# A change to a kernel

A Trainium2 kernel in raw Bass. Each change is traced through the code before it is run; then its result is given, and at the end why.

## The inputs

From the reference program:

~~~python
D_MODEL = 1024
BATCH = 1
SEQ = 256
DEPTH = 2
GRID_W = 64
CTX_LEN = 256
N_MIXERS = 4
Q_BLOCK = 128
ROPE_BASE = 10000.0
EPS = 1e-6
ADA_CHUNKS = 6
RET_HEADS = 4
RET_DK = D_MODEL // RET_HEADS
RET_DV = 2 * RET_DK
RET_CHUNK = 128
DIFF_HEADS = 8
DIFF_DH = D_MODEL // (2 * DIFF_HEADS)
DIFF_DV = 2 * DIFF_DH
NA_HEADS = 16
NA_DH = D_MODEL // NA_HEADS
NA_WIN_H = 8
NA_WIN_W = 16
MLA_HEADS = 16
MLA_Q_RANK = 256
MLA_KV_RANK = 128
MLA_NOPE = 64
MLA_ROPE = 32
MLA_V = 64
MLA_QK = MLA_NOPE + MLA_ROPE
FFN_HIDDEN = -(-8 * D_MODEL // (3 * 256)) * 256
CHUNK = 64
D_FF = 4096
LN_EPS = 1e-5
NORM_EPS = 1e-6
H_A = 4
DK_A = 128
DV_A = 128
CONV_K = 4
A_QK = H_A * DK_A
A_V = H_A * DV_A
H_B = 4
D_B = 128
B_PREV = 8
REL_CLIP = 128
B_W = H_B * D_B
H_C = 8
HKV_C = 2
G_C = H_C // HKV_C
D_C = 64
WINDOW = 128
C_PREV = WINDOW // CHUNK
C_Q = H_C * D_C
C_KV = HKV_C * D_C
N_BRANCH = 3
IN_SPLITS = (A_QK, A_QK, A_V, H_A, H_A, A_V, B_W, B_W, B_W, C_Q, C_KV, C_KV)
D_IN = sum(IN_SPLITS)
def setup_inputs(seed=0):
    out = dict(first_inputs(seed))
    for name, value in second_inputs(seed + 1).items():
        if name != "x":
            out[name + "_2"] = value
    return out
def setup_inputs(seed=0):
    import zlib
    import numpy as np
    out = dict(_drawn_inputs(seed))
    spreads = {}
    factors = {'ret_norm_g': 8.0,
     'diff_q_norm_g': 8.0,
     'diff_k_norm_g': 8.0,
     'diff_lambda': 8.0,
     'diff_subln_g': 25.116,
     'b_in_2': 8.0,
     'a_log_2': 4.779,
     'gdn_norm_g_2': 44.279,
     'rel_bias_2': 29.55,
     'sinks_2': 30.62,
     'b_gate_2': 8.0}
    for name, (base, spread) in spreads.items():
        noise = np.random.default_rng([zlib.crc32(name.encode()), seed]).standard_normal(out[name].shape)
        drawn = base * np.exp(spread * noise) if base else spread * noise
        out[name] = jnp.asarray(drawn.astype(out[name].dtype))
    for name, factor in factors.items():
        out[name] = (out[name] * factor).astype(out[name].dtype)
    return out
~~~

## The kernel

This version passes the check below. Parts that the changes do not touch are left out, as marked.

~~~python
import math
from contextlib import ExitStack
import numpy as np
import concourse.bass as bass
from concourse import mybir
F32 = mybir.dt.float32
F32R = mybir.dt.float32r
ALU = mybir.AluOpType
ACT = mybir.ActivationFunctionType
AX = mybir.AxisListType.X
P = 128
D = 1024
DC = D // P
T = 256
TT = 2 * T
CTX, LAT = slice(0, T), slice(T, TT)
# ... lines 17 to 25 left out
RAW, SPLIT = 4, 2
# ... lines 27 to 42 left out
    for name, tiles, groups in phases:
# ... lines 44 to 55 left out
def build(nc, ws, xt, col1, row1, col2, row2, relb, cst, ret_cst, ret_dist, c64, crow, aw, lnrow, out):
    KB = 1024
    base = -(-nc.sbuf_base // 64) * 64
    def at(name, shape, kb, dtype=F32):
        return nc.alloc_sbuf_tensor_at(name, shape, dtype, offset=base + int(kb * KB) // 32 * 32)
    raw = at("raw", [P, RAW, 16, P], 0)
# ... lines 62 to 71 stand in the diff
    bandC = at("bandC", [P, 3 * P], 93)
    cs = at("cs", [P, 6, P], 96)
# ... lines 74 to 81 left out
    lgam = at("lgam", [P, 8], 103.2)
    lam = at("lam", [P, 4], 103.3)
    small = at("small", [P, 16], 103.4)
    softx = at("softx", [P, 2, 16], 103.5)
    rr = at("rr", [P, TT], 104)
    ada_row = at("ada_row", [4, 2, T], 104)
    AR = 106
# ... lines 89 to 104 left out
    y_lo = at("y_lo", [P, 16, TT], AR, F32R)
    gs = at("gs", [P, 2, TT], AR + 84)
    gp = at("gp", [P, 2, TT], AR + 88)
    hid_hi = at("hid_hi", [P, FFN_B, TT], AR, F32R)
    hid_lo = at("hid_lo", [P, FFN_B, TT], AR + 44, F32R)
    fs = at("fs", [P, 2, TT], AR + 88)
    c_rows = at("c_rows", [P, 2, D], AR + 101)
    aT = at("aT", [P, 2, D], AR + 92)
    x_tok = at("x_tok", [P, 2, D], AR + 101.5)
    ln_rows = [at("ln1_rows", [P, 2, D], AR), at("ln2_rows", [P, 2, D], AR + 64)]
    rowsum = at("rowsum", [P, 2, 2], 103.65)
# ... lines 116 to 130 left out
    d_hi = at("d_hi", [P, DC, T], AR + 84, F32R)
    d_lo = at("d_lo", [P, DC, T], AR + 92, F32R)
# ... lines 133 to 140 stand in the diff
    CV = at("CV", [P, 12, T], AR + 48)
    za = at("za", [P, 4, T], AR + 60)
# ... lines 143 to 183 left out
    m_hi = at("m_hi", [P, DC, T], AR + 76, F32R)
    m_lo = at("m_lo", [P, DC, T], AR + 84, F32R)
    with ExitStack() as ctx:
        ps = ctx.enter_context(nc.psum_tensor("ps", [P, 8, 512], F32))
        def sem(name):
            return ctx.enter_context(nc.semaphore(name))
        raw_full = [sem(f"raw_full{s}") for s in range(RAW)]
        (hi_done, lo_done, tile_used, sums_taken, mod_ready, tables_in, params_in, layer_used,
# ... lines 192 to 201 stand in the diff
            "ho_turned", "ho_copied", "ada_taken"))
        (lam_dot, lam_exp, qk_ready, qk_sq, qk_sums, qk_sums_taken, qk_std, drot_ready, drot_taken,
         s_ready, s_max, s_exp, s_prob, s_turned, s_copied, so_ready, so_taken, so_sq, so_sum, so_var,
         so_std) = map(sem, (
            "lam_dot", "lam_exp", "qk_ready", "qk_sq", "qk_sums", "qk_sums_taken", "qk_std", "drot_ready", "drot_taken", "s_ready", "s_max", "s_exp", "s_prob", "s_turned", "s_copied", "so_ready",
            "so_taken", "so_sq", "so_sum", "so_var", "so_std"))
        (kswap_ready, kswap_taken, conv_silu, n_sq, n_sum, n_var, n_std,
         b_s, b_max, b_exp, b_prob, b_turned, b_copied, b_o, b_taken, bias_ready) = map(sem, (
# ... lines 210 to 212 left out
        (g_mid, g_lin, g_exp, g_ln, g_rate, gd_ready, gd_sums, gd_taken, gd_exp, gd_turned,
         gd_diff, gd_decay, gd_kk, inv_ready, inv_p, inv_pc, inv_done, inv_next, uw_ready,
         uw_taken, sc_w, sc_v, sc_s, sc_next, go_sq, go_sum, go_var, go_std, out_done) = map(sem, (
# ... lines 216 to 219 left out
        waits_passed, ada_turned, cond_ready, cols_in, tables_ready, consts_in = map(sem, ("waits_passed", "ada_turned", "cond_ready", "cols_in", "tables_ready", "consts_in"))
        go_copied, block_ready = map(sem, ("go_copied", "block_ready"))
        (kc_in, za_in, conv_qk, conv_v, ba_in, ba_twice, gates_ready, k_taken, v_turned, v_taken) = map(sem, (
            "kc_in", "za_in", "conv_qk", "conv_v", "ba_in", "ba_twice", "gates_ready", "k_taken", "v_turned",
            "v_taken"))
        uu_ready = sem("uu_ready")
        half_done = sem("half_done")
        part_done, x_ready, hi_half, first_hi, sq_added = map(sem, (
            "part_done", "x_ready", "hi_half", "first_hi", "sq_added"))
        y_part, mu_ready, rstd_ready, z_ready, part_mu, s0_ready, z_turned, x_turned, x_copied, rows_in, m_ready = map(sem, (
# ... lines 230 to 242 stand in the diff
            count = total - first if count is None else count
            turns = count // per
            done = 0
            if turns > 1:
                with eng.Fori(0, turns) as i:
                    for u in range(per):
                        body(i, u, n0 + first + u, i * (per // 4) + layer * (NL // 4))
                done = turns * per
            for u in range(done, count):
                body(0, u, n0 + first + u, layer * (NL // 4))
# ... lines 253 to 255 left out
        FFN_IN_ADA = [2, 1] * 11
        FFN_OUT_ADA = [2, 2, 2, 2, 2, 2, 2, 1, 0, 0, 0]
# ... lines 258 to 262 left out
        def group(phase, layer, g):
            return layer * GL + g + PH[phase][1]
        def raw_slot(s):
            return s % RAW
        def pair(phase, g):
# ... lines 268 to 273 stand in the diff
            g += PH[phase][1]
            return 2 * (g % 2) + g // 2 % 2
        @block.sync
        def _(sp):
# ... lines 278 to 286 left out
            sp.wait_ge(block_ready, DC * (NORMS + 1))
            sp.dma_start(out, X[:, :, LAT]).then_inc(out_done, 16)
            sp.wait_ge(out_done, 16)
        @block.gpsimd
        def _(pool):
            pool.dma_start(cs[:], cst[:, 0:768].rearrange("p (a b) -> p a b", b=P)).then_inc(consts_in, 16)
            pool.dma_start(lgam[:], row1[:, 0:8]).then_inc(logit_in, 16)
            pool.wait_ge(tile_used, ADA_FIRST - 1 + SPLIT)
            pool.dma_start(c_rows[:], crow.rearrange("p (a b) -> p a b", b=D)).then_inc(c_rows_in, 16)
            pool.dma_start(dist[:], ret_dist).then_inc(dist_in, 16)
            pool.dma_start(rope_r[:], ret_cst).then_inc(tables_in, 16)
            pool.wait_ge(sums_taken, group("ffn_out0", 0, 2) + 2)
# ... lines 299 to 328 left out
        def _(pe):
            mm = nc.tensor.matmul
            def pass_wait():
                pe.sem_inc(waits_passed)
# ... lines 333 to 340 left out
            def wait_tile(s, turn):
                pe.wait_ge(lo_done, turn * 4 + s + 1)
            def wide(phase, layer, rhs_hi, rhs_lo, width, first=0, count=None, ring=False, blocks=None, early=None):
                if width == T and not ring:
                    pe.wait_ge(sums_taken, group(phase, layer, first + 2))
                    pass_wait()
                def body(i, u, s, turn):
                    wait_tile(s, turn)
                    ahead = 1 if width == TT else -1
                    pe.wait_ge(sums_taken, group(phase, layer, i * 4 + first + u + ahead))
                    b = pair(phase, first + u) if width == TT else bank(phase, first + u)
                    o = [ps[:, b + mi, 0:TT] if width == TT else ps[:, b, mi * T:(mi + 1) * T] for mi in range(2)]
                    if blocks is not None and first + u == 0:
                        for c in range(DC):
                            pe.wait_ge(block_ready, blocks + c + 1)
                            pass_wait()
                            for mi in range(2):
                                ins = product(o[mi], mi * DC + c, s, rhs_hi[:, c, :], rhs_lo[:, c, :],
                                              c == 0 and (mi == 0 or width == TT),
                                              c == DC - 1 and (mi == 1 or width == TT))
                    else:
                        for mi in range(2):
                            if mi and early is not None:
                                early(first + u)
                            for c in range(DC):
# ... lines 366 to 371 stand in the diff
                    pe.wait_ge(sums_taken, group(phase, layer, i * 4 + first + u + (1 if nblk == 4 else -1)))
                    b = pair(phase, first + u) if nblk == 4 else bank(phase, first + u)
                    for kb in range(nblk):
                        o = ps[:, b + kb // 2, (kb % 2) * T:(kb % 2 + 1) * T].rearrange("p (a b) -> p a b", b=P)
                        for c in range(DC):
                            tok = slice(kb * P, kb * P + P)
                            ins = product_rows(o, slice(c, 16, DC), s, x_hi[:, c, tok], x_lo[:, c, tok],
                                               c == 0, c == DC - 1)
                    ins.then_inc(tile_used, 1)
                    if after is not None:
                        after(u)
                tiles(phase, layer, pe, body, first, count, per=4 if after is None else 16)
            def deep(phase, layer, rhs_hi, rhs_lo, width, parts, complete, early=None):
                def body(i, u, s, turn):
                    wait_tile(s, turn)
                    q = u % parts
                    if q == 0:
                        pe.wait_ge(sums_taken, group(phase, layer, u // parts + 1))
                    if u == parts - 1:
                        pe.wait_ge(operand_ready, complete)
                        pass_wait()
                    b = pair(phase, u // parts)
                    for mi in range(2):
                        if mi and early is not None:
                            early(u)
                        for c in range(DC):
                            ins = product(ps[:, b + mi, 0:width], mi * DC + c, s, rhs_hi[:, q * DC + c, :],
                                          rhs_lo[:, q * DC + c, :], q == 0 and c == 0, q == parts - 1 and c == DC - 1)
                    ins.then_inc(tile_used, 1)
                tiles(phase, layer, pe, body, per=4 * parts)
            def ffn_out(phase, cols, number, after=None):
                width = cols.stop - cols.start
                pe.wait_ge(sums_taken, group(phase, 0, 2))
                def body(first):
                    def run(i, u, s, turn):
                        wait_tile(s, turn)
                        for ci in range(2):
                            blk = bass.ds(i * 8 + 2 * (u + first) + ci, 1)
                            for m in range(DC):
                                ins = product(ps[:, m, 0:width], ci * DC + m, s, hid_hi[:, blk, cols], hid_lo[:, blk, cols],
                                              first == 0 and ci == 0, False)
                        ins.then_inc(tile_used, 1)
                    return run
# ... lines 415 to 427 left out
            def squares(q, cols, some, sq, bank_=5):
                width = cols.stop - cols.start
                for c in some:
                    pe.wait_ge(sq_ready, q * DC + c + 1)
                    pass_wait()
                    ins = mm(ps[:, bank_, 0:width], ones, sq[:, c, 0:width], start=c == 0, stop=c == DC - 1)
                if c == DC - 1:
                    ins.then_inc(square_sum, 1)
            def added_squares(q, width, sq, number):
# ... lines 437 to 443 stand in the diff
                    ready(u)
                    if u < total - 1:
                        order = [(ci, tb, cg) for ci in range(2) for tb in range(2) for cg in range(2)]
                    else:
# ... lines 448 to 454 stand in the diff
                        if u == total - 1 and ci == 1 and (tb, cg) != (1, 1):
                            ins.then_inc(y_part, 1)
                    ins.then_inc(tile_used, 1)
                tiles(phase, layer, pe, body, per=16)
# ... lines 459 to 473 stand in the diff
                for c in range(DC):
                    nc.tensor.transpose(ps[:, 4 + 2 * (c % 2), (c // 2) * P:(c // 2 + 1) * P], x_tok[:, 0, c * P:c * P + P], ident)
                for c in (0, 2, 4, 6, 1, 3, 5, 7):
                    if c < 2:
                        pe.wait_ge(z_ready, n * 3 + 2 + c)
                        pass_wait()
# ... lines 480 to 497 left out
            def ada_rows_raw(t, bank_):
                pe.wait_ge(raw_full[raw_slot(t)], 16 * (t // RAW + 1))
# ... lines 500 to 533 left out
            def ret_scores(h, part):
# ... lines 535 to 538 left out
                for kb in range(3 * part, 3 * part + 3):
                    own, cols = (kb, LAT) if kb < 4 else (kb - 4, CTX)
# ... lines 541 to 775 left out
            for t in (2, 3):
# ... lines 777 to 780 left out
                        ins = product(ps[:, t, mi * T:(mi + 1) * T], mi * DC + c, s, d_hi[:, c, :], d_lo[:, c, :],
                                      c == 0, c == DC - 1)
# ... lines 783 to 805 stand in the diff
                have(2)
                wide("w_in", layer, l_hi, l_lo, T, 4, 8, ring=True)
                values("w_in", layer, l_hi, l_lo, 2, 12, 2)
                wide("w_in", layer, l_hi, l_lo, T, 14, 2, ring=True)
                def key_value(i, u, s, turn):
                    wait_tile(s, turn)
                    pe.wait_ge(sums_taken, group("w_in", layer, 15))
# ... lines 813 to 822 left out
                def rates(i, u, s, turn):
                    wait_tile(s, turn)
                    pe.wait_ge(sums_taken, group("w_in", layer, 16))
# ... lines 826 to 1038 left out
                pass_wait()
# ... lines 1040 to 1043 left out
                def branch(i, u, s, turn):
                    wait_tile(s, turn)
                    for half in range(2):
                        g = 2 * (u + 4) + half
                        pe.wait_ge(sums_taken, group("w_br", layer, g + 1))
# ... lines 1049 to 1054 left out
                have(3)
                tiles("w_br", layer, pe, branch, 4, 2)
# ... lines 1057 to 1067 stand in the diff
        def _(act):
            fn = nc.scalar.activation
            def split_hi(s, turn):
                act.wait_ge(raw_full[raw_slot(s)], turn * 16 + 16 * (s // 4 + 1))
                act.wait_ge(tile_used, turn * 4 + s + 1)
                nc.scalar.copy(w_hi[:, s % SPLIT], raw[:, raw_slot(s)]).then_inc(hi_done, 1)
# ... lines 1074 to 1081 left out
            def next_hi(q, s, turn, half):
                if half == 0:
                    act.wait_ge(raw_full[raw_slot(s)], turn * 16 + 16 * (s // 4 + 1))
# ... lines 1085 to 1087 left out
            def squares(q, cols, some, sq):
                for c in some:
                    fn(sq[:, c, 0:cols.stop - cols.start], X[:, c, cols], ACT.Square).then_inc(sq_ready, 1)
            def scales(q, cols, gains, hi, sq=None):
                for c in range(DC):
                    act.wait_ge(scaled, q * DC + c + 1)
# ... lines 1094 to 1110 left out
            def layer_norm(n, phase, layer, j):
# ... lines 1112 to 1134 left out
                def high(c):
                    if c % 2 == 0:
                        act.wait_ge(x_even, n * 3 + c // 2)
                    nc.scalar.copy(l_hi[:, c, :], X[:, c, LAT]).then_inc(normed, 1)
# ... lines 1139 to 1150 left out
            def ada_gains(layer, which, parts):
                def of(c):
                    return [(part, (mod[:, layer, 8 * (which + 1) + c, j:j + 1], mod[:, layer, 8 * which + c, j:j + 1]))
                            for part, j in parts]
# ... lines 1155 to 1170 stand in the diff
               ).then_inc(silu_c_ready, 1)
            def ada_hi(t, used, count):
                act.wait_ge(raw_full[raw_slot(t)], 16 * (t // RAW + 1))
                if used:
                    act.wait_ge(tile_used, used + SPLIT)
                nc.scalar.copy(w_hi[:, t % SPLIT], raw[:, raw_slot(t)]).then_inc(hi_done, count)
# ... lines 1177 to 1180 left out
            for c in range(DC):
                fn(SQ[:, c, :], X[:, c, :], ACT.Square).then_inc(sq_ready, 1)
            ada_hi(4, 3, 1)
            ada_hi(5, 4, 1)
            act.wait_ge(square_sum, 1)
            fn(root0[:], ps[:, 5, :], ACT.Ln, scale=1.0 / D, bias=eps_col[:, 0:1])
            act.drain()
            fn(root0[:], root0[:], ACT.Exp, scale=-0.5).then_inc(std_ready, 1)
            ada_hi(7, 6, 2)
            ada_hi(8, 5, 1)
            act.wait_ge(mod_scaled, 1)
            act.wait_ge(mod_ready, ADA_FIRST)
            for c in range(DC):
                act.wait_ge(scaled, c + 1)
# ... lines 1195 to 1198 left out
                else:
                    act.drain()
                    nc.scalar.copy(h_hi[:, c, :], SQ[:, c, :]).then_inc(normed, 2)
# ... lines 1202 to 1204 left out
            def next_aT(many):
                for _ in range(many):
                    n = next(aT_count)
                    if n >= 2:
                        act.wait_ge(aT_used, n - 1)
                    act.dma_start(aT[:, n % 2], aw[n]).then_inc(aT_full[n % 2], 16)
            act.wait_ge(c_rows_in, 16)
# ... lines 1212 to 1221 stand in the diff
                    next_aT(plan[u + 1])
                return body
            def ret_decays(i, u, s, turn):
                split_hi(s + SPLIT, turn)
                next_aT(RET_QKV_ADA[u + 1] if u else 0)
                h = u // 2
                if u == 1:
                    act.wait_ge(lgam_ready, 1)
                    act.wait_ge(dist_in, 16)
                if u % 2 == 1:
                    if h:
                        act.wait_ge(decays_ready, h)
                    for d in range(2):
                        fn(expd[:, d], dist[:, d], ACT.Exp, scale=lgam[:, 4 * d + h:4 * d + h + 1]
                           ).then_inc(decays_exp, 1)
# ... lines 1237 to 1363 left out
            act.wait_ge(sums_taken, group("diff_out", 0, 3) + 2)
            squares(3, LAT, range(6), SQ_LAT)
            last = PH["diff_out"][0] + 3 + SPLIT
            next_hi(3, last, 0, 0)
            act.wait_ge(sums_taken, group("diff_out", 0, 4) + 2)
            squares(3, LAT, range(6, DC), SQ_LAT)
            next_hi(3, last, 0, 1)
# ... lines 1371 to 1387 stand in the diff
                act.wait_ge(params_in, layer * 48 + 48)
                layer_norm(layer * 3, "ff1_out", layer, 0)
                def in_split(i, u, s, turn):
                    if u == 15:
                        n = s + SPLIT
                        act.wait_ge(raw_full[raw_slot(n)], turn * 16 + 16 * (n // 4 + 1))
                        act.wait_ge(tile_used, turn * 4 + n + 1)
                        nc.scalar.copy(w_hi[:, n % SPLIT, 0:DC, 0:8], raw[:, raw_slot(n), 0:DC, 0:8]).then_inc(hi_done, 1)
                    else:
                        split_hi(s + SPLIT, turn)
                    if u == 9:
                        act.wait_ge(za_in, layer + 1)
                        fn(za[:], za[:], ACT.Silu).then_inc(za_ready, 1)
# ... lines 1401 to 1405 left out
                    elif u == 16:
                        act.wait_ge(conv_v, layer + 1)
                        fn(CV[:, 8:12], CV[:, 8:12], ACT.Silu).then_inc(conv_silu, 1)
# ... lines 1409 to 1413 left out
                def gate_out(k, function):
# ... lines 1415 to 1418 left out
                    for mi in range(2):
                        blk = (2 * k + 8 + mi) % 24
# ... lines 1421 to 1438 left out
                for r in range(8):
                    act.wait_ge(b_max, layer * 8 + r + 1)
                    sx = sxb[:, r % 2]
                    for qb, own in ((0, slice(0, P)), (1, slice(P, 3 * P))):
                        for a in range(1 if r < 4 else 2):
                            n = 2 * qb + a
                            t = TT2[:, r % 2, a, own]
                            ins = fn(t, t, ACT.Exp, bias=sx[:, 4 + n:5 + n], scale=1.0 if r < 4 else 0.125,
                                     accum_out=sx[:, 8 + n:9 + n])
# ... lines 1448 to 1469 left out
                fn(gsuf[:], gsuf[:], ACT.Exp).then_inc(gd_exp, 1)
# ... lines 1471 to 1473 left out
                fn(DT[:], DT[:], ACT.Exp).then_inc(gd_decay, 1)
# ... lines 1475 to 1491 left out
                only_split("w_br", layer, 4)
# ... lines 1493 to 1499 stand in the diff
                layer_norm(layer * 3 + 2, "ff2_out", layer, 2)
        @block.vector
        def _(dve):
            tt, ts, stt, copy = (nc.vector.tensor_tensor, nc.vector.tensor_scalar, nc.vector.scalar_tensor_tensor,
                                 nc.vector.tensor_copy)
            def split_lo(s, turn):
                dve.wait_ge(hi_done, turn * 4 + s + 1)
                tt(w_lo[:, raw_slot(s)], raw[:, raw_slot(s)], w_hi[:, s % SPLIT].bitcast(F32), ALU.subtract
                   ).then_inc(lo_done, 1)
            aT_count = iter(range(len(ADA_HALVES)))
            def ada_halves(many):
                for _ in range(many):
# ... lines 1512 to 1518 left out
                    stt(aT[:, n % 2], aT[:, n % 2], 1.0, c_rows[:, 1], ALU.mult, ALU.mult,
                        accum_out=mod[:, l, b, 1:2]).then_inc(aT_used, 1)
# ... lines 1521 to 1529 left out
            def each(phase, layer, take, first=0, count=None, per=4, split_first=False, ada=None):
                def body(i, u, s, turn):
                    if split_first:
                        split_lo(s + SPLIT, turn)
                    dve.wait_ge(tile_used, turn * 4 + s + 1 + SPLIT)
                    take(i, u)
                    if not split_first:
                        split_lo(s + SPLIT, turn)
                    if ada is not None:
                        ada_halves(ada[u])
                tiles(phase, layer, dve, body, first, count, per if ada is None else 32)
            def halves(hi, lo, src):
                copy(hi, src)
                dve.drain()
                return tt(lo, src, hi.bitcast(F32), ALU.subtract)
            def next_lo(q, s, half, own=None, own_hi=None):
# ... lines 1546 to 1549 left out
                own, own_hi = (raw_slot(s), s % SPLIT) if own is None else (own, own_hi)
# ... lines 1551 to 1554 left out
            def lo_part(q, c, lo, hi, v):
                dve.wait_ge(normed, q * DC + c + 1)
                tt(lo[:, c, :], v, hi[:, c, :].bitcast(F32), ALU.subtract).then_inc(block_ready, 1)
            def norm(q, cols, hi, lo, sq, then=None):
                width = cols.stop - cols.start
                dve.wait_ge(std_ready, q + 1)
                for c in range(DC + 2):
                    if c < DC:
                        tt(sq[:, c, 0:width], X[:, c, cols], rr[:, 0:width], ALU.mult).then_inc(scaled, 1)
# ... lines 1564 to 1566 left out
                copy(small[:, 15:16], small[:, 14:15]).then_inc(operand_ready, 1)
            def add_squares(q, width, sq):
                dve.wait_ge(sq_ready, q * DC + 6)
                tt(sq[:, 0:2, 0:width], sq[:, 0:2, 0:width], sq[:, 2:4, 0:width], ALU.add)
                dve.drain()
                tt(sq[:, 0:2, 0:width], sq[:, 0:2, 0:width], sq[:, 4:6, 0:width], ALU.add)
                dve.drain()
                tt(sq[:, 0, 0:width], sq[:, 0, 0:width], sq[:, 1, 0:width], ALU.add).then_inc(sq_added, 1)
            def layer_norm(n, phase, layer, j, factor):
# ... lines 1576 to 1582 stand in the diff
                    ts(negmu[:, tb:tb + 1], rowsum[:, tb, 0:1], rowsum[:, tb, 1:2], -1.0 / D, ALU.add, ALU.mult
                       ).then_inc(mu_ready, 1)
                def weights_lo(s, count, half):
                    next_lo(3 + 2 * n + count, s + turn * 4, half, raw_slot(s), s % SPLIT)
# ... lines 1587 to 1596 left out
                ts(lnt[:, 0:1], rowsum[:, 1, 0:1], -2.0 / D, None, ALU.mult).then_inc(part_mu, 1)
# ... lines 1598 to 1602 left out
                ts(x_tok[:, 0], x_tok[:, 0], negmu[:, 0:1], inv_std[:, 0:1], ALU.add, ALU.mult).then_inc(z_ready, 1)
# ... lines 1604 to 1645 left out
                copy(small[:, 15:16], small[:, 14:15]).then_inc(operand_ready, 1)
            def own_rows(j, layer, tb):
                if tb == 0:
                    dve.wait_ge(rows_in, layer * 32 + 16 * j + 16)
                x = x_tok[:, tb]
                tt(x, x, ln_rows[j][:, 0], ALU.mult)
                dve.drain()
# ... lines 1653 to 1669 stand in the diff
            dve.sem_inc(sums_taken, 2)
            dve.sem_inc(layer_used, 1)
            nc.vector.memset(small[:], 0.0)
# ... lines 1673 to 1678 left out
            halves(cond4[:, :, 0:2], cond4[:, :, 2:4], silu_c[:]).then_inc(cond_ready, 1)
# ... lines 1680 to 1689 left out
            def one_more(*chunks):
# ... lines 1691 to 1693 left out
                ins.then_inc(mod_scaled, 1)
# ... lines 1695 to 1708 left out
            for t in range(ADA_FIRST):
# ... lines 1710 to 1722 left out
                elif t == 6:
                    dve.wait_ge(x_in, 16)
                    dve.wait_ge(std_ready, 1)
# ... lines 1726 to 1735 left out
            for c in range(2, DC):
                first_parts(c)
                if c == 5:
                    split_lo(ADA_FIRST + 1, 0)
            dve.drain()
# ... lines 1741 to 1750 stand in the diff
            dve.drain()
            tt(rr[:, 8:16], rr[:, 8:16], small[:, 0:8], ALU.mult)
            dve.drain()
            tt(small[:, 8:16], small[:, 8:16], rr[:, 8:16], ALU.mult)
            dve.drain()
            stt(lgam[:], lgam[:], 0.0, small[:, 8:16], ALU.min, ALU.subtract).then_inc(lgam_ready, 1)
            def take_qk(i, u):
                b = pair("ret_qkv", u)
                copy(QK[:, bass.ds(i * 8 + 2 * u, 2), :], ps[:, b:b + 2, :]).then_inc(sums_taken, 1)
            def make_decays(h):
                dve.wait_ge(dist_in, 16)
                dve.wait_ge(decays_exp, 2 * h + 2)
                tt(expd[:, :, 2:4], expd[:, :, 2:4], dist[:, 2:4, 2:4], ALU.mult)
                dve.drain()
                tt(DM[:, h], expd[:, 0], expd[:, 1], ALU.add).then_inc(decays_ready, 1)
# ... lines 1766 to 1813 left out
            def take_g(i, u):
                dve.wait_ge(silu_ready, i * 4 + u + 1)
                for mi in range(2):
                    blk = i * 8 + 2 * u + mi
                    own = i * 4 + 2 * (u // 2) + 8 * (u % 2) + mi
# ... lines 1819 to 2002 left out
            each("diff_out", 0, take_diff_out, 0, 3, per=8)
# ... lines 2004 to 2006 left out
            take_diff_out(0, 3)
# ... lines 2008 to 2014 stand in the diff
            ffn_out("ffn_out1", 1, 1, lat)
            for c in range(5, DC):
                first_lo(c)
            split_lo(PH["ffn_out1"][0] + 10 + SPLIT, 0)
            dve.drain()
            copy(small[:, 15:16], small[:, 14:15]).then_inc(operand_ready, 1)
            for layer in range(LAYERS2):
# ... lines 2022 to 2028 stand in the diff
                def conv_step(st):
                    for tap in (0, 1) if st % 2 == 0 else (2, 3):
                        for blk in (st - st % 2, st - st % 2 + 1):
                            w = cols2[:, C_CONV + tap * 12 + blk:C_CONV + tap * 12 + blk + 1]
                            x = QKVp[:, blk, tap:tap + T]
# ... lines 2034 to 2118 left out
                def soft_max(r):
# ... lines 2120 to 2135 left out
                    else:
                        top, low, far = (sx[:, i:i + 4].rearrange("p (q h) -> p q h", h=2) for i in (0, 4, 16))
# ... lines 2138 to 2164 left out
                def two_rates():
                    dve.wait_ge(ba_twice, layer + 1)
                    for hp, half in enumerate(HALVES):
                        own = ps[half, 3, 0:32].rearrange("p (n h) -> p h n", h=8)
# ... lines 2169 to 2351 left out
                halves(o_hi[:, 0:4, :], o_lo[:, 0:4, :], oA[:]).then_inc(operand_ready, 1)
# ... lines 2353 to 2355 left out
                def last_branch(i, u):
# ... lines 2357 to 2365 left out
                    if u == 1:
                        dve.drain()
                        copy(small[:, 15:16], small[:, 14:15]).then_inc(operand_ready, 1)
                tiles("w_br", layer, dve, lambda i, u, s, turn: (last_branch(i, u), split_lo(s + SPLIT, turn)), 4, 2)
                tiles("w_out", layer, dve, lambda i, u, s, turn: split_lo(s + SPLIT, turn), 0, 2)
                layer_norm(layer * 3 + 1, "w_out", layer, 1, 1.0 / ALPHA)
# ... lines 2372 to 2379 stand in the diff
def blocks1024(w):
    return w.reshape(8, P, -1, 2, P).transpose(2, 1, 3, 0, 4).reshape(-1, P, 16, P)
# ... lines 2382 to 2444 left out
def kernel(**inp):
# ... lines 2446 to 2449 left out
    ada = blocks1024(a["ada_w"][0])
# ... lines 2451 to 2460 left out
    for l in range(LAYERS2):
        for k in ("1", "2"):
            if k == "2":
                w = a["w_in_2"][l]
                small = np.zeros((D, 2 * P), f32)
# ... lines 2466 to 2517 left out
~~~

## The check

Each version is built for the chip and then run in the instruction-level simulator with its race detector on. The run must end, and the outputs must be finite and agree with the reference within bounds. A version can fail by a data race, a semaphore race, a deadlock, NaN or inf, wrong values, a read of memory that it has not written, or a refusal by the build. The simulator fills memory that was never written with NaN and refuses most reads of bytes that still belong to an earlier tile.

## Change 1, to the kernel above

~~~diff
--- before.py
+++ after.py
@@ -62,10 +62,9 @@
     w_lo = at("w_lo", [P, RAW, 16, P], 0, F32R)
     w_hi = at("w_hi", [P, SPLIT, 16, P], 32, F32R)
     X = at("X", [P, DC, TT], 48)
-    h_hi = at("h_hi", [P, DC, TT], 64, F32R)
-    h_lo = at("h_lo", [P, DC, TT], 80, F32R)
-    l_hi = at("l_hi", [P, DC, T], 64, F32R)
-    l_lo = at("l_lo", [P, DC, T], 72, F32R)
+    h_both = at("h_both", [P, 2, DC, TT], 64, F32R)
+    l_both = at("l_both", [P, 2, DC, T], 64, F32R)
+    h_hi, h_lo, l_hi, l_lo = h_both[:, 0], h_both[:, 1], l_both[:, 0], l_both[:, 1]
     relB = at("relB", [P, 4, 3 * P], 80)
     rows2 = at("rows2", [P, NROW2], 88)
     bandB = at("bandB", [P, 3 * P], 91)
@@ -133,8 +132,8 @@
     lamv = at("lamv", [P, 4, 64], AR + 100)
     fh_hi = at("fh_hi", [P, FF_B, T], AR, F32R)
     fh_lo = at("fh_lo", [P, FF_B, T], AR + 32, F32R)
-    gs2 = at("gs2", [P, 2, T], AR + 88)
-    gp2 = at("gp2", [P, 2, T], AR + 92)
+    ag = at("ag", [P, 2, 2, T], AR + 88)
+    low_part = at("low_part", [P, 2, 2, T], AR + 92)
     gate = at("gate", [P, 24, T], AR)
     o_hi = at("o_hi", [P, 12, T], AR + 24, F32R)
     o_lo = at("o_lo", [P, 12, T], AR + 36, F32R)
@@ -192,10 +191,10 @@
          x_in, silu_c_ready, operand_ready, silu_ready) = map(sem, (
             "hi_done", "lo_done", "tile_used", "sums_taken", "mod_ready", "tables_in", "params_in",
             "layer_used", "x_in", "silu_c_ready", "operand_ready", "silu_ready"))
-        (sq_ready, square_sum, std_ready, scaled, normed, lgam_exp, lgam_one,
-         lgam_ln, decays_exp, decays_ready, lgam_ready) = map(sem, (
+        (sq_ready, square_sum, std_ready, scaled, normed, lgam_linear, lgam_curve,
+         decays_exp, decays_ready, lgam_ready) = map(sem, (
             "sq_ready", "square_sum", "std_ready", "scaled", "normed",
-            "lgam_exp", "lgam_one", "lgam_ln", "decays_exp", "decays_ready", "lgam_ready"))
+            "lgam_linear", "lgam_curve", "decays_exp", "decays_ready", "lgam_ready"))
         (rot_ready, rot_taken, att_ready, att_decayed, ho_ready, ho_var, ho_std, ho_normed, ho_turned, ho_copied,
          ada_taken) = map(sem, (
             "rot_ready", "rot_taken", "att_ready", "att_decayed", "ho_ready", "ho_var", "ho_std", "ho_normed",
@@ -230,13 +229,14 @@
             "y_part", "mu_ready", "rstd_ready", "z_ready", "part_mu", "s0_ready", "z_turned", "x_turned", "x_copied", "rows_in",
             "m_ready"))
         x_even = sem("x_even")
+        low_ready, halves_added = sem("low_ready"), sem("halves_added")
         shifted = sem("shifted")
         unit_done = sem("unit_done")
         d_ready = sem("d_ready")
         aT_full = [sem(f"aT_full{n}") for n in range(2)]
         aT_used, c_rows_in, c_rows_ready = map(sem, ("aT_used", "c_rows_in", "c_rows_ready"))
-        (logit_in, dist_in, lam_in, band_in, mod_scaled, lgam_abs, za_ready) = map(sem, (
-            "logit_in", "dist_in", "lam_in", "band_in", "mod_scaled", "lgam_abs", "za_ready"))
+        (logit_in, dist_in, lam_in, band_in, mod_scaled, za_ready) = map(sem, (
+            "logit_in", "dist_in", "lam_in", "band_in", "mod_scaled", "za_ready"))
         block = ctx.enter_context(nc.Block())
         def tiles(phase, layer, eng, body, first=0, count=None, per=4):
             n0, _, total = PH[phase]
@@ -268,6 +268,8 @@
             return 2 * ((PH[phase][1] + g) % 2)
         HALVES = [slice(0, 64), slice(64, P)]
         BESIDE_HEADS = [10] * 4 + [14] * 4 + [8] * 2
+        def ring(u):
+            return 2 * (u % 4)
         def low_bank(phase, g):
             return (g + PH[phase][1]) % 2
         def bank(phase, g):
@@ -366,6 +368,23 @@
                                 ins = product(o[mi], mi * DC + c, s, rhs_hi[:, c, :], rhs_lo[:, c, :], c == 0, c == DC - 1)
                     ins.then_inc(tile_used, 1)
                 tiles(phase, layer, pe, body, first, count, per=4 if early is None else 16)
+            def wide_both(phase, layer, rhs, first=0, count=None, blocks=None):
+                def body(i, u, s, turn):
+                    wait_tile(s, turn)
+                    pe.wait_ge(sums_taken, group(phase, layer, i * 4 + first + u - 1))
+                    for n in range(2 * DC):
+                        c, mi = (n // 2, n % 2) if blocks is not None else (n % DC, n // DC)
+                        if blocks is not None and mi == 0:
+                            pe.wait_ge(block_ready, blocks + c + 1)
+                            pass_wait()
+                        o, blk = ps[:, ring(first + u) + mi, :], mi * DC + c
+                        mm(o.rearrange("p (a b) -> p a b", b=T), w_hi[:, s % SPLIT, blk], rhs[:, :, c, :], start=c == 0, stop=False)
+                        ins = mm(o[:, 0:T], w_lo[:, raw_slot(s), blk], rhs[:, 0, c, :], start=False, stop=c == DC - 1)
+                    ins.then_inc(tile_used, 1)
+                if blocks is not None:
+                    pe.wait_ge(sums_taken, group(phase, layer, first + 2))
+                    pass_wait()
+                tiles(phase, layer, pe, body, first, count)
             def values(phase, layer, x_hi, x_lo, nblk, first, count, after=None):
                 def body(i, u, s, turn):
                     wait_tile(s, turn)
@@ -437,7 +456,7 @@
                 pe.wait_ge(sq_added, number)
                 pass_wait()
                 mm(ps[:, 5, 0:width], ones, sq[:, 0, 0:width], start=True, stop=False)
-            def rows_out(phase, layer, x_hi, x_lo, ready):
+            def rows_out(phase, layer, x_hi, x_lo, ready, low):
                 total = PH[phase][2]
                 def body(i, u, s, turn):
                     wait_tile(s, turn)
@@ -448,7 +467,7 @@
                         order = [(ci, tb, cg) for tb in range(2) for cg in range(2) for ci in range(2)]
                     for ci, tb, cg in order:
                         tok = slice(tb * P, tb * P + P)
-                        o = ps[:, 4 + tb + 2 * cg, :].rearrange("p (a b) -> p a b", b=P)
+                        o = ps[:, low + tb + 2 * cg, :].rearrange("p (a b) -> p a b", b=P)
                         k = 2 * u + ci
                         ins = product_rows(o, slice(8 * ci + 4 * cg, 8 * ci + 4 * cg + 4), s, x_hi[:, k, tok], x_lo[:, k, tok],
                                            k == 0, k == 2 * total - 1)
@@ -459,15 +478,12 @@
             def ff_out(phase, in_phase, layer, complete):
                 def ready(u):
                     if u == 0:
-                        pe.wait_ge(x_copied, layer + 1)
-                        pass_wait()
-                    elif u == 14:
                         pe.wait_ge(sums_taken, group(in_phase, layer, 30) + 2)
                         pass_wait()
                     elif u == 15:
                         pe.wait_ge(operand_ready, complete)
                         pass_wait()
-                rows_out(phase, layer, fh_hi, fh_lo, ready)
+                rows_out(phase, layer, fh_hi, fh_lo, ready, 0)
             def turned_norm(n):
                 pe.wait_ge(z_ready, n * 3 + 1)
                 pass_wait()
@@ -783,23 +799,28 @@
                 ins.then_inc(tile_used, 1)
             added_squares(3, T, SQ_LAT, 2)
             squares(3, LAT, range(6, DC), SQ_LAT)
-            wide("ffn_in1", 0, h_hi[:, :, LAT], h_lo[:, :, LAT], T, 0, 4, blocks=3 * DC)
+            wide_both("ffn_in1", 0, h_both[:, :, :, LAT], 0, 1, blocks=3 * DC)
             pe.wait_ge(operand_ready, 7)
-            wide("ffn_in1", 0, h_hi[:, :, LAT], h_lo[:, :, LAT], T, 4, ring=True)
+            wide_both("ffn_in1", 0, h_both[:, :, :, LAT], 1, 1)
+            wide_both("ffn_in1", 0, h_both[:, :, :, LAT], 2)
             pe.wait_ge(operand_ready, 8)
             ffn_out("ffn_out1", slice(0, T), 1)
             for layer in range(LAYERS2):
                 def have(k):
                     pe.wait_ge(operand_ready, layer * 7 + 9 + k)
                     pass_wait()
-                wide("ff1_in", layer, l_hi, l_lo, T, 0, 4, blocks=layer * 3 * DC + 4 * DC)
-                have(0)
+                wide_both("ff1_in", layer, l_both, 0, 1, blocks=layer * 3 * DC + 4 * DC)
                 for tb in range(2):
                     for c in range(DC):
                         tok = slice(T + tb * P, T + tb * P + P)
                         ins = nc.tensor.transpose(ps[:, 4 + 2 * tb + c // 4, (c % 4) * P:(c % 4 + 1) * P], X[:, c, tok], ident)
                 ins.then_inc(x_turned, 1)
-                wide("ff1_in", layer, l_hi, l_lo, T, 4, ring=True)
+                have(0)
+                wide_both("ff1_in", layer, l_both, 1, 1)
+                pe.wait_ge(x_copied, layer + 1)
+                pass_wait()
+                wide_both("ff1_in", layer, l_both, 2, 2)
+                wide_both("ff1_in", layer, l_both, 4)
                 ff_out("ff1_out", "ff1_in", layer, layer * 7 + 10)
                 turned_norm(layer * 3)
                 wide("w_in", layer, l_hi, l_lo, T, 0, 4, blocks=layer * 3 * DC + 5 * DC)
@@ -1057,11 +1078,12 @@
                 def merged(u):
                     pe.wait_ge(m_ready, layer * 4 + u + 1)
                     pass_wait()
-                rows_out("w_out", layer, m_hi, m_lo, merged)
+                rows_out("w_out", layer, m_hi, m_lo, merged, 4)
                 turned_norm(layer * 3 + 1)
-                wide("ff2_in", layer, l_hi, l_lo, T, 0, 4, blocks=layer * 3 * DC + 6 * DC)
+                wide_both("ff2_in", layer, l_both, 0, 1, blocks=layer * 3 * DC + 6 * DC)
                 have(5)
-                wide("ff2_in", layer, l_hi, l_lo, T, 4, ring=True)
+                wide_both("ff2_in", layer, l_both, 1, 3)
+                wide_both("ff2_in", layer, l_both, 4)
                 ff_out("ff2_out", "ff2_in", layer, layer * 7 + 15)
                 turned_norm(layer * 3 + 2)
         @block.scalar
@@ -1155,16 +1177,20 @@
                 return of
             def swiglu(phase, layer, dst, width, number, first=0, count=None):
                 def body(i, u, s, turn):
-                    if width == T:
-                        split_hi(s + SPLIT, turn)
-                    b = pair(phase, u) if width == TT else bank(phase, u)
+                    b = pair(phase, u)
                     act.wait_ge(tile_used, turn * 4 + s + 1 + SPLIT)
                     act.wait_ge(sums_taken, group(phase, layer, i * 4 + first + u + 1))
                     fn(dst[:, u % 2, 0:width], ps[:, b, 0:width], ACT.Silu).then_inc(silu_ready, 1)
-                    if width == TT:
-                        split_hi(s + SPLIT, turn)
-                        next_aT((FFN_IN_ADA + FFN_OUT_ADA)[u + 1])
-                tiles(phase, layer, act, body, first, count, per=4 if width == T else 32)
+                    split_hi(s + SPLIT, turn)
+                    next_aT((FFN_IN_ADA + FFN_OUT_ADA)[u + 1])
+                def body_both(i, u, s, turn):
+                    b, own = ring(first + u), (first + u) % 2
+                    act.wait_ge(tile_used, turn * 4 + s + 1 + SPLIT)
+                    nc.scalar.copy(low_part[:, own], ps[:, b:b + 2, T:TT]).then_inc(low_ready, 1)
+                    split_hi(s + SPLIT, turn)
+                    act.wait_ge(halves_added, layer * 64 + i * 4 + first + u + number - 30 + 1)
+                    fn(ag[:, (first + u) % 2, 0], ag[:, (first + u) % 2, 0], ACT.Silu).then_inc(silu_ready, 1)
+                tiles(phase, layer, act, body if width == TT else body_both, first, count, per=4 if width == T else 32)
             both = [(CTX, 0), (LAT, 1)]
             act.wait_ge(cols_in, 16)
             fn(silu_c[:], cols1[:, C_COND:C_COND + 16].rearrange("p (a b) -> p a b", b=2), ACT.Silu
@@ -1212,10 +1238,10 @@
             fn(c_rows[:], c_rows[:], ACT.Silu).then_inc(c_rows_ready, 1)
             logs_and_exps()
             next_aT(2)
-            act.wait_ge(lgam_abs, 1)
-            fn(small[:, 0:8], small[:, 0:8], ACT.Exp).then_inc(lgam_exp, 1)
-            act.wait_ge(lgam_one, 1)
-            fn(small[:, 8:16], rr[:, 0:8], ACT.Ln).then_inc(lgam_ln, 1)
+            act.wait_ge(lgam_linear, 1)
+            fn(small[:, 0:8], small[:, 0:8], ACT.Exp).then_inc(lgam_curve, 1)
+            act.wait_ge(lgam_linear, 2)
+            fn(small[:, 8:16], rr[:, 0:8], ACT.Ln).then_inc(lgam_curve, 1)
             def split_ada(phase, plan):
                 def body(i, u, s, turn):
                     split_hi(s + SPLIT, turn)
@@ -1371,17 +1397,18 @@
             rms_root(3, T)
             act.wait_ge(mod_scaled, 4)
             scales(3, LAT, ada_gains(1, 3, [(slice(0, T), 1)]), h_hi[:, :, LAT], SQ_LAT)
-            swiglu("ffn_in1", 0, fs, T, 30)
+            swiglu("ffn_in1", 0, None, T, 30)
             only_split("ffn_out1", 0, 0, 10)
             for c in range(DC):
                 act.wait_ge(x_ready, DC + c + 1)
                 nc.scalar.copy(l_hi[:, c, :], X[:, c, LAT]).then_inc(first_hi, 1)
             only_split("ffn_out1", 0, 10, 1)
             for layer in range(LAYERS2):
-                swiglu("ff1_in", layer, gs2, T, 52, 0, 4)
+                swiglu("ff1_in", layer, None, T, 52, 0, 1)
                 act.wait_ge(x_turned, layer + 1)
                 nc.scalar.copy(x_tok[:].rearrange("p a (b c) -> p (a b) c", b=2), ps[:, 4:8, :]).then_inc(x_copied, 1)
-                swiglu("ff1_in", layer, gs2, T, 52, 4)
+                swiglu("ff1_in", layer, None, T, 52, 1, 3)
+                swiglu("ff1_in", layer, None, T, 52, 4)
                 logs_and_exps()
                 only_split("ff1_out", layer, 0, 14, per=16)
                 split_halves("ff1_out", layer)
@@ -1493,7 +1520,7 @@
                 only_split("w_out", layer, 0, 2)
                 split_halves("w_out", layer)
                 layer_norm(layer * 3 + 1, "w_out", layer, 1)
-                swiglu("ff2_in", layer, gs2, T, 84)
+                swiglu("ff2_in", layer, None, T, 84)
                 logs_and_exps()
                 only_split("ff2_out", layer, 0, 14, per=16)
                 split_halves("ff2_out", layer)
@@ -1576,7 +1603,7 @@
                 last, turn = PH[phase][0] + PH[phase][2] - 1, layer * (NL // 4)
                 def add(tb, cg):
                     x = x_tok[:, tb, cg * 512:cg * 512 + 512]
-                    stt(x, ps[:, 4 + tb + 2 * cg, :], factor, x, ALU.mult, ALU.add, accum_out=rowsum[:, tb, cg:cg + 1]
+                    stt(x, ps[:, (4 if phase == "w_out" else 0) + tb + 2 * cg, :], factor, x, ALU.mult, ALU.add, accum_out=rowsum[:, tb, cg:cg + 1]
                         ).then_inc(sums_taken, 1)
                 def mean(tb):
                     dve.drain()
@@ -1653,17 +1680,30 @@
                 tt(x, x, ln_rows[j][:, 1], ALU.add)
             def swiglu(phase, layer, gates, prods, hi, lo, width, number, ada=None, first=0, count=None, after=None):
                 def take(i, u):
-                    b = pair(phase, u) if width == TT else bank(phase, u)
-                    up = ps[:, b + 1, 0:TT] if width == TT else ps[:, b, T:TT]
+                    b = pair(phase, u)
+                    up = ps[:, b + 1, 0:TT]
                     dve.wait_ge(silu_ready, layer * 64 + i * 4 + first + u + number + 1)
                     tt(prods[:, u % 2, 0:width], gates[:, u % 2, 0:width], up, ALU.mult)
                     dve.drain()
                     blk = bass.ds(i * 4 + first + u, 1)
                     halves(hi[:, blk, 0:width], lo[:, blk, 0:width], prods[:, u % 2:u % 2 + 1, 0:width]
                            ).then_inc(sums_taken, 1)
+                def body_both(i, u, s, turn):
+                    b, own = ring(first + u), (first + u) % 2
+                    dve.wait_ge(low_ready, layer * 64 + i * 4 + first + u + number - 30 + 1)
+                    tt(ag[:, own], ps[:, b:b + 2, 0:T], low_part[:, own], ALU.add).then_inc(halves_added, 1)
+                    split_lo(s + SPLIT, turn)
+                    dve.wait_ge(silu_ready, layer * 64 + i * 4 + first + u + number + 1)
+                    tt(ag[:, own, 1], ag[:, own, 0], ag[:, own, 1], ALU.mult)
+                    dve.drain()
+                    blk = bass.ds(i * 4 + first + u, 1)
+                    halves(hi[:, blk, 0:T], lo[:, blk, 0:T], ag[:, own, 1:2]).then_inc(sums_taken, 1)
                     if after is not None:
                         after(u)
-                each(phase, layer, take, first, count, split_first=width == T, ada=ada)
+                if width == TT:
+                    each(phase, layer, take, first, count, ada=ada)
+                else:
+                    tiles(phase, layer, dve, body_both, first, count)
                 if count is None:
                     dve.drain()
                     copy(small[:, 15:16], small[:, 14:15]).then_inc(operand_ready, 1)
@@ -1741,10 +1781,10 @@
             copy(small[:, 15:16], small[:, 14:15]).then_inc(operand_ready, 1)
             dve.drain()
             dve.wait_ge(logit_in, 16)
-            stt(small[:, 0:8], lgam[:], -1.0, lgam[:], ALU.mult, ALU.min).then_inc(lgam_abs, 1)
-            dve.wait_ge(lgam_exp, 1)
-            ts(rr[:, 0:8], small[:, 0:8], 1.0, None, ALU.add).then_inc(lgam_one, 1)
-            dve.wait_ge(lgam_ln, 1)
+            stt(small[:, 0:8], lgam[:], -1.0, lgam[:], ALU.mult, ALU.min).then_inc(lgam_linear, 1)
+            dve.wait_ge(lgam_curve, 1)
+            ts(rr[:, 0:8], small[:, 0:8], 1.0, None, ALU.add).then_inc(lgam_linear, 1)
+            dve.wait_ge(lgam_curve, 2)
             ts(rr[:, 8:16], rr[:, 0:8], -1.0, 1e-30, ALU.add, ALU.max)
             dve.drain()
             nc.vector.reciprocal(rr[:, 8:16], rr[:, 8:16])
@@ -2008,7 +2048,7 @@
             next_lo(3, last + SPLIT, 0)
             next_lo(3, last + SPLIT, 1)
             norm(3, LAT, h_hi[:, :, LAT], h_lo[:, :, LAT], SQ_LAT)
-            swiglu("ffn_in1", 0, fs, fs, hid_hi, hid_lo, T, 30)
+            swiglu("ffn_in1", 0, None, None, hid_hi, hid_lo, T, 30)
             def first_lo(c):
                 dve.wait_ge(first_hi, c + 1)
                 tt(l_lo[:, c, :], X[:, c, LAT], l_hi[:, c, :].bitcast(F32), ALU.subtract).then_inc(block_ready, 1)
@@ -2022,7 +2062,7 @@
                 def ff_out(phase, n, j):
                     tiles(phase, layer, dve, lambda i, u, s, turn: split_lo(s + SPLIT, turn), 0, 14, per=16)
                     layer_norm(layer * 3 + n, phase, layer, j, 0.5 / ALPHA)
-                swiglu("ff1_in", layer, gs2, gp2, fh_hi, fh_lo, T, 52)
+                swiglu("ff1_in", layer, None, None, fh_hi, fh_lo, T, 52)
                 dve.wait_ge(x_copied, layer + 1)
                 dve.wait_ge(params_in, layer * 48 + 48)
                 ff_out("ff1_out", 0, 0)
@@ -2372,8 +2412,8 @@
                 def own_after(u):
                     if u in (1, 3):
                         own_rows(1, layer, u // 2)
-                swiglu("ff2_in", layer, gs2, gp2, fh_hi, fh_lo, T, 84, None, 0, 4, own_after)
-                swiglu("ff2_in", layer, gs2, gp2, fh_hi, fh_lo, T, 84, None, 4)
+                swiglu("ff2_in", layer, None, None, fh_hi, fh_lo, T, 84, None, 0, 4, own_after)
+                swiglu("ff2_in", layer, None, None, fh_hi, fh_lo, T, 84, None, 4)
                 ff_out("ff2_out", 2, 2)
                 dve.drain()
                 copy(small[:, 15:16], small[:, 14:15]).then_inc(layer_used, 1)
~~~

### Trace

1. Hunks in order.
- h_hi/h_lo/l_hi/l_lo become slices of `h_both`, `l_both` at 64 KB.
- gs2/gp2 become `ag` at AR+88 and `low_part` at AR+92.
- lgam semaphores merge into `lgam_linear`, `lgam_curve`.
- `low_ready`, `halves_added` are new.
- `ring(u)` gives a pair of PSUM banks.
- `wide_both` is a new PE body.
- `rows_out` takes `low`: 0 for ff, 4 for w_out. The waits in `ff_out` move.
- PE calls for ffn_in1, ff1_in, ff2_in change, and the transposes and `have(0)` swap places.
- ACT and DVE get `body_both`; layer_norm `add` reads from bank 0 or 4.

2. Addresses. `h_both` is 2*8*512*4 = 32 KB at 64, so half 0 is 64..80 and half 1 is 80..96, as before. `l_both` is 16 KB: 64..72 and 72..80, as before. `ag` is 4*256*4 = 4 KB, AR+88..92; `low_part` is AR+92..96. During ffn_in1, hid ends at AR+88. In the ff phases fh ends at AR+64 and ln2_rows at AR+72; x_tok starts at AR+101.5. d_lo (AR+92..100) and m_lo (AR+84..92) overlap the new buffers. ACT writes `low_part` only after `tile_used` of the new phase's tile, and matmuls complete in program order, so every reader of d_lo or m_lo is done. DVE writes `ag` after `low_ready`, later still. aT (AR+92) shares bytes with d_lo, so its use must end before diff. The left-out tensors and pool loads near AR+90..96 cannot be checked.

3. Arithmetic of `wide_both`. The first mm streams rhs[:, :, c, :], which is [P,2,256] = 512 columns, into one whole bank: w_hi*x_hi in 0:T and w_hi*x_lo in T:TT. The second adds w_lo*x_hi to 0:T. Could `start` clear something live? `start=c == 0` is the first write to that bank for each mi, and mi=0 and 1 own different banks, so interleaving them with `blocks` is safe. The three products match the hi/lo scheme, and 512 fp32 exactly fill a bank.

4. Ring reuse. `sums_taken` starts at 2. Tile g waits for base+g-1, which means base+g-3 groups taken, so phase tile g-4 is taken. Ring pairs repeat every 4: g=0 banks 0,1; g=1 2,3; g=2 4,5; g=3 6,7; g=4 0,1. That matches. The first tiles wait at `group(phase, layer, first + 2)`, which is every earlier phase's group. In loops, first=4 gives ring(4..7) and first=2 gives 4,6,0,2; a turn of four tiles leaves them unchanged. ffn_in1 has 22 tiles: ACT and DVE run five turns, then u=20 and 21 with i=0, rings 0 and 2. PE has tile 20 at first=2, u=2 of the final turn: ring(4)=0. They agree.

5. Semaphore values. `number - 30 + 1`: ffn_in1 gives 1..22, ff1_in 23..54, ff2_in 55..86, and ff1_in of layer 1 starts at 64+23 = 87. They are contiguous, with one increment per tile on one engine. silu_ready keeps its numbering.

6. One tile across ACT and DVE. ACT waits `tile_used`, copies T:TT, increments low_ready, splits, then waits halves_added. DVE waits low_ready, adds, increments halves_added, and splits on hi_done. ACT has issued that split before its halves_added wait, so no cycle forms. Could both engines read one bank at once? DVE reads 0:T only after the ACT copy completed; ACT's next copy is in the next pair. PE rewrites the pair after sums_taken, which follows both reads.

7. Double buffers. low_part[own] at g is rewritten after ACT waited halves_added for g-2 (indeed g-1), so DVE's read is over. DVE's product reads ag[own,1], written by its own earlier add. Is that ordered? The add increments halves_added, ACT waits on it, and DVE waits on the resulting silu_ready: closed. A `dve.drain()` stands before `halves`. ag[own] is rewritten two tiles later: silu_ready ordered ACT's use, and DVE's own last read of it lies before tile g+1's drain.

8. Weight slots. Tile s+2 shares w_hi slot s%2. split_hi still waits for tile_used turn*4+(s+2)+1, meaning tile s done. DVE dropped its own tile_used wait, but low_ready and hi_done both follow ACT's.

9. Transposes before `have(0)`. They write banks 4..7 after tile 0, whose opening wait freed all earlier groups; tile 0 sits in 0,1. They read X[:, c, LAT]. Is X ready without operand_ready? Tile 0 waited block_ready for all eight c. In layer 0, DVE's `first_lo` subtracts from X after first_hi, itself after x_ready. In layer 1 normed comes from a copy that read X, so X was written. Tile 1 uses 2,3; tiles 2 and 3 use 4..7 only after the `x_copied` wait. ACT reaches that copy after tile 0 alone, needing nothing from tile 2. No cycle.

10. ff_out in banks 0..3. `ready(0)` waits group 30 + 2 = base+32, so tiles 0..29 are taken. Tile 28 held 0,1 and tile 29 held 2,3: both free. Tiles 30,31 are in 4..7, untouched by ff_out. Operand blocks for u=0..14 are 0..29, covered; u=15 (30, 31) waits operand_ready. The removed x_copied wait now stands before tile 2.

11. layer_norm adds read from bank 0 for ff and 4 for w_out, matching `rows_out`. turned_norm transposes into 4..7 after z_ready, past DVE's tile 31. The next phase's first tile waits for all groups, the four adds included. For ff2_in, tile 2 in banks 4,5 follows all block_ready values, so the transposed values have been copied out. Bank 5's squares before ffn_in1 were read before std_ready, hence before block_ready.

12. lgam chain: linear 1, curve 1, linear 2, curve 2, strictly alternating between DVE and ACT. No wait can be met early.

13. Legality. The add has one PSUM input and one SBUF input; ACT reads two banks in one instruction, as `QK` and `x_tok` copies do; shapes are [P,2,256] throughout. `after` fires at u=1,3 in the unrolled four tiles. FF1 and FF2 calls with count None signal operand_ready once, as before.

14. Weighing. No fault follows from the printed lines. The riskiest new access is ff_out writing banks 0..3 while tiles 30,31 are pending; `group(in_phase, layer, 30) + 2` at u=0 closes it. The residual risk is unseen tenants of AR+90..92 and AR+94..96. The forecast is a pass.

Verdict before the run: it passes the check (chance of passing: 84 in 100).

### Result

The version passed the check. It also gave the right result on a Trainium2 chip.

## Why change 1 passed

A near version read memory that it had not written, or went out of bounds:

~~~text
RuntimeError: Attempt to read data for sbuf tensor h_both_96 (id: 53) accessed memory that's potentially conflicting with
  - h_hi_53 (line 60, 
~~~

From that version to this one:

~~~diff
--- before.py
+++ after.py
@@ -63,8 +63,7 @@
     w_hi = at("w_hi", [P, SPLIT, 16, P], 32, F32R)
     X = at("X", [P, DC, TT], 48)
-    h_hi = at("h_hi", [P, DC, TT], 64, F32R)
-    h_lo = at("h_lo", [P, DC, TT], 80, F32R)
-    l_hi = at("l_hi", [P, DC, T], 64, F32R)
-    l_lo = at("l_lo", [P, DC, T], 72, F32R)
+    h_both = at("h_both", [P, 2, DC, TT], 64, F32R)
+    l_both = at("l_both", [P, 2, DC, T], 64, F32R)
+    h_hi, h_lo, l_hi, l_lo = h_both[:, 0], h_both[:, 1], l_both[:, 0], l_both[:, 1]
     relB = at("relB", [P, 4, 3 * P], 80)
     rows2 = at("rows2", [P, NROW2], 88)
@@ -108,6 +107,4 @@
     hid_hi = at("hid_hi", [P, FFN_B, TT], AR, F32R)
     hid_lo = at("hid_lo", [P, FFN_B, TT], AR + 44, F32R)
-    h_both = at("h_both", [P, 2, DC, TT], 64, F32R)
-    l_both = at("l_both", [P, 2, DC, T], 64, F32R)
     fs = at("fs", [P, 2, TT], AR + 88)
     c_rows = at("c_rows", [P, 2, D], AR + 101)
~~~

The place most easily broken is the new operand `rhs[:, :, c, :]` in `wide_both`: PE reads hi and lo halves through one tensor, while ACT and DVE write them as `h_hi`, `h_lo`, `l_hi`, `l_lo`. The line that keeps it right is `h_hi, h_lo, l_hi, l_lo = h_both[:, 0], h_both[:, 1], l_both[:, 0], l_both[:, 1]`, so every write goes into the tensor that PE reads.

The near version allocated `h_hi` at 64 and `h_lo` at 80, and separately `h_both` over the same 32 KB. The addresses were identical: half 0 is 64..80, half 1 is 80..96. Its message names a read of `h_both_96` whose bytes conflict with `h_hi_53`. The printed part names no instruction; a `wide_both` matmul is likely. The deciding rule, from the message and the stated check, is that most reads of bytes still belonging to another tensor are refused.

The rest holds too. Tile g waits for base+g-1, so tile g-4 has left its ring pair. `ff_out` enters banks 0..3 only after tiles 28 and 29 are taken, by `group(in_phase, layer, 30) + 2`. ACT's `low_ready` precedes DVE's read of the same bank.

The trace in hindsight. The forecast was right. Steps 4, 6 and 10 carry the PSUM and semaphore case, and their counts hold on recount. Step 2 compares only byte ranges, which were the same in the refused near version; step 1's "become slices" states the deciding fact, but no step draws on it.

Step 13 is false in places. "shapes are [P,2,256] throughout": the Silu and the product work on `ag[:, own, 0]` and `ag[:, own, 1]`, [P,256]. "ACT reads two banks in one instruction, as `QK`" copies do: the `QK` copy in `take_qk` runs on DVE; the `x_tok` copy is ACT's, and reads four banks.

Step 2 left tenants near AR+90..96 open, resting on left-out lines; the pass settles that for the checked runs. Its hid end at AR+88 needs `FFN_B`, not printed.

To carry over. When a change makes an engine read two buffers through one combined tensor, check that the writers' names are views of that tensor; separate allocations may overlap, as `raw` and `w_lo` do, but the simulator refuses most reads through one of them while the bytes still belong to another, even where the addresses are equal.
